# A change to a kernel

A Trainium2 kernel in raw Bass. Each change is traced through the code before it is run; then its result is given, and at the end why.

## The inputs

From the reference program:

~~~python
D_MODEL = 1024
BATCH = 1
SEQ = 256
DEPTH = 2
DEC_BATCH = 8
DEC_SEQ = 4
PAST_LEN = 2048
PAGE_SIZE = 128
N_MIXERS = 2
N_GLA_LAYERS = (DEPTH + 1) // 2
N_MLSTM_LAYERS = DEPTH // 2
N_DENSE_LAYERS = (DEPTH + 1) // 2
N_MOE_LAYERS = DEPTH // 2
QK_W = D_MODEL // 2
V_W = D_MODEL
GLA_HEADS = 4
GLA_DK = QK_W // GLA_HEADS
GLA_DV = V_W // GLA_HEADS
GLA_RANK = 16
GLA_TAU = 16.0
GLA_IN = 2 * QK_W + 2 * V_W + GLA_RANK
MLSTM_HEADS = 8
MLSTM_DK = QK_W // MLSTM_HEADS
MLSTM_DV = V_W // MLSTM_HEADS
GATE_CAP = 15.0
FORGET_BIAS = 3.0
MLSTM_IN = 2 * QK_W + 2 * V_W + 2 * MLSTM_HEADS
CHUNK = 64
D_FF = 2816
N_EXPERTS = 8
TOP_K = 2
D_FF_EXPERT = 3584
EPS = 1e-6
F32 = jnp.float32
kernel_name = 'gla_mlstm_hybrid_moe_decode_step'
~~~

The reference program's inputs, by name, type and shape:

~~~text
x_prompt: float32 [1, 256, 1024]
x_sample: float32 [8, 4, 1024]
state_gla_S: float32 [1, 8, 4, 128, 256]
state_mlstm_C: float32 [1, 8, 8, 64, 128]
state_mlstm_n: float32 [1, 8, 8, 64]
state_mlstm_m: float32 [1, 8, 8]
norm_mix: float32 [2, 1024]
norm_ffn: float32 [2, 1024]
norm_final: float32 [1024]
gla_w_in: float32 [1, 1024, 3088]
gla_w_a2: float32 [1, 16, 512]
gla_b_a: float32 [1, 512]
gla_g_norm: float32 [1, 4, 256]
gla_w_out: float32 [1, 1024, 1024]
mlstm_w_in: float32 [1, 1024, 3088]
mlstm_b_gate: float32 [1, 16]
mlstm_g_norm: float32 [1, 8, 128]
mlstm_w_out: float32 [1, 1024, 1024]
ffn_w_gu: float32 [1, 1024, 5632]
ffn_w_down: float32 [1, 2816, 1024]
moe_w_router: float32 [1, 1024, 8]
moe_b_router: float32 [1, 8]
moe_w_gu: float32 [1, 8, 1024, 7168]
moe_w_down: float32 [1, 8, 3584, 1024]
~~~

## The kernel

This version passes the check below. Parts that the changes do not touch are left out, as marked.

~~~python
from contextlib import ExitStack
import concourse.bass as bass
from concourse import mybir
F32 = mybir.dt.float32
F32R = mybir.dt.float32r
I32 = mybir.dt.int32
U32 = mybir.dt.uint32
ALU = mybir.AluOpType
ACT = mybir.ActivationFunctionType
AX_X = mybir.AxisListType.X
P = 128
D = 1024
KT = D // P
NP_, NB, NS = 256, 8, 4
NSM = NB * NS
T = NP_ + NSM
L = 64
NC = NP_ // L
TT = 3
TS = [(0, P), (P, P), (NP_, NSM)]
QK = 512
GH, GDV = 4, 256
MH, MDV = 8, 128
RANK = 16
# ... lines 25 to 27 left out
NE, FE = 8, 3584
# ... lines 29 to 43 left out
WIDE = 512
STEPS = FE // WIDE
HALF = KT // 2
# ... lines 47 to 55 left out
    for kt in range(KT):
# ... lines 57 to 127 left out
    for kt in range(KT):
        use(f"Mh{kt}", kt)
    for kt in range(KT):
# ... lines 131 to 138 left out
def trunk_kernel(nc, ins, outs):
    uses, static_turns = bank_plan()
    (y_p, y_s, S_p, C_p, n_p, m_p, S_s, C_s, n_s, m_s) = outs
    with ExitStack() as ctx:
        def sb(name, shape, dt=F32):
            return ctx.enter_context(nc.sbuf_tensor(name, shape, dt))
        def sem(name):
            return ctx.enter_context(nc.semaphore(name))
# ... lines 147 to 151 left out
        rbc = sb("rbc", [P, 2, T])
# ... lines 153 to 155 left out
        before = sb("before", [P, P])
# ... lines 157 to 170 left out
        par_rows = sb("par_rows", [52, P])
        par = sb("par", [P, 52])
        g_final = sb("g_final", [P, D])
        w_lr = sb("w_lr", [P, KT, RANK])
        w_gate = sb("w_gate", [P, KT, 2 * MH])
        w_a2 = sb("w_a2", [RANK, QK])
        w_rt = sb("w_rt", [P, KT, NE])
        b_rt = sb("b_rt", [P, NE])
        b_i = sb("b_i", [MH, 1])
        b_f = sb("b_f", [MH, 1])
        lr_sb = sb("lr_sb", [RANK, T])
        eb = sb("eb", [P, 4, NC + NB])
        rows = sb("rows", [MH, 10, T])
        m_chunk = sb("m_chunk", [MH, 3, NC + NB])
        a_tok = sb("a_tok", [P, TT, 2, MH])
        n_st = sb("n_st", [P, 2, 4])
        n_sm = sb("n_sm", [P, 4, NB])
# ... lines 188 to 195 left out
        st = sb("st", [P, 6, TT])
# ... lines 197 to 225 left out
        xtok = area(9216, TT, D)
# ... lines 227 to 232 left out
        o0 = area(4608, 8, T)
        sq0 = area(2304, 8, T)
        gate_r = area(6912, 8, T)
        v_tok = area(9216, TT, D)
        kz = area(12288, NC + 1, QK)
# ... lines 238 to 251 left out
        num = area(22144, MH, T)
# ... lines 253 to 259 left out
        ffp = rbc
# ... lines 261 to 270 left out
        h_tok = es("h_tok", [P, TT, D])
        x_acc = es("x_acc", [P, TT, D])
        sg = es("sg", [CAP, 2, WIDE])
        act = es("act", [CAP, WIDE])
        ye = es("ye", [CAP, D])
        selT = es("selT", [CAP, TT * P])
# ... lines 277 to 282 stand in the diff
        qz_zero = sem("qz_zero")
        slot_loaded = [sem(f"slot_loaded{s}") for s in range(RING)]
        fhi_ready = sem("fhi_ready")
# ... lines 286 to 299 left out
        inv_ready = sem("inv_ready")
        h_ready = sem("h_ready")
# ... lines 302 to 312 left out
        rowx_ready = sem("rowx_ready")
        f_ready = sem("f_ready")
        gated_ready = sem("gated_ready")
# ... lines 316 to 339 left out
        fmean_ready = sem("fmean_ready")
        finv_ready = sem("finv_ready")
# ... lines 342 to 348 stand in the diff
            return ring[:, s * SLOT:(s + 1) * SLOT], s
        def expert_slot(j):
# ... lines 351 to 363 left out
        def mixer_loads(l, w_in, w_out):
# ... lines 365 to 370 left out
            for c in range(D // COLS):
                yield v[:, :, c * COLS:(c + 1) * COLS], full(f"{l}w{2 * c + 1}")
        def ffn_loads():
            v = ins["ffn_w_gu"][0].rearrange("(t p) n -> p t n", p=P)
# ... lines 375 to 377 left out
            v = ins["ffn_w_down"][0].rearrange("(t p) n -> p t n", p=P)
            for c in range(D // COLS):
# ... lines 380 to 382 left out
        static_loads = [*mixer_loads("L0", ins["gla_w_in"], ins["gla_w_out"]), *ffn_loads(),
                        *mixer_loads("L1", ins["mlstm_w_in"], ins["mlstm_w_out"])]
        assert len(static_loads) == N_STATIC
# ... lines 386 to 393 left out
        assert len(expert_order) == PER
# ... lines 395 to 417 left out
            ac.wait_ge(*loop_full(TB, nth, i))
            ac.activation(aT_hi[:, :, :], psum[TB][:, 0:4 * CAP].rearrange("p (f c) -> p f c", f=4), ACT.Copy).then_inc(hi_ready, 1)
# ... lines 420 to 427 stand in the diff
                sp.dma_start(dst[:, 0:k * n].rearrange("p (k n) -> p k n", k=k), src).then_inc(slot_loaded[s], 16)
            w_gu, w_dn = ins["moe_w_gu"][0], ins["moe_w_down"][0]
            def load(e, j):
                kind, nth, x = expert_order[j]
                dst, s = expert_slot(j)
                if kind == "d":
                    r = nth * WIDE + x * 2 * P
                    src = w_dn[bass.ds(e, 1), r:r + 2 * P, :].rearrange("e (t p) n -> p (e t) n", p=P)
                else:
                    c = nth * WIDE + (FE if kind == "u" else 0)
                    src = w_gu[bass.ds(e, 1), x * HALF * P:(x + 1) * HALF * P, c:c + WIDE].rearrange("e (t p) n -> p (e t) n", p=P)
                out = dst.rearrange("p (k n) -> p k n", k=src.shape[1])
                sp.dma_start(out, src).then_inc(slot_loaded[s], 16)
            for j in range(PER):
                if j < RING:
                    sp.wait_ge(*static_loads[N_STATIC + j - RING][1])
                else:
                    sp.wait_ge(wlo_ready, j - RING + 1)
                load(0, j)
            def load_pass(i, e):
                for j in range(PER):
                    sp.wait_ge(wlo_ready, i * PER + (j - RING + 1))
                    load(e, j)
            with sp.Fori(1, NE - 1) as e:
                load_pass(e, e)
            sp.wait_ge(table_ready, 1)
            n_items = sp.value_load(tab_i[0:1, 15:16], min_val=NE, max_val=NE + MORE)
            with sp.Fori(NE - 1, n_items) as i:
                e = sp.value_load(tab_i[0:1, bass.ds(i, 1)], min_val=0, max_val=NE - 1)
                load_pass(i, e)
        @block.gpsimd
        def _(gp):
            made = [0]
            def c(ins_):
                made[0] += 1
                ins_.then_inc(const_ready, 1)
                gp.wait_ge(const_ready, made[0])
# ... lines 465 to 467 left out
            c(gp.memset(ident[:, :], 0.0))
            keep(ident[:, :], ALU.not_equal, [[-1, P]], 1, fill=1.0)
# ... lines 470 to 475 stand in the diff
            keep(causal[:, :], ALU.is_ge, [[1, P]], -1)
            keep(causal[:, :].rearrange("p (c t) -> p c t", c=2), ALU.is_ge, [[-L, 2], [0, L]], 1)
# ... lines 478 to 495 left out
            small = {"allow_small_or_imprecise_dtypes": True}
            c(gp.iota(slot_no[:, :], [[1, CAP]], 0, 0, **small))
            c(gp.iota(expert_no[:, :], [[1, NE]], 0, 0, **small))
            c(gp.iota(cand_e[:, :, :], [[0, 2], [1, NE]], 0, 0, **small))
            c(gp.iota(cand_skip[:, :, :], [[CAP, 2], [0, NE]], CAP, 0, **small))
            c(gp.iota(more_no[:, :], [[1, MORE]], 1, 0, **small))
            c(gp.memset(tab_pos[:, :], -BIG))
            c(gp.memset(tab_gate[:, :], 0.0))
            c(gp.memset(st[:, :, :], 1.0))
            assert made[0] == N_CONST, made[0]
            def load_S(b):
                gp.dma_start(Ss[:, b % 3], ins["state_gla_S"][0, b].rearrange("h k v -> k h v")).then_inc(S_loaded[b % 3], 16)
# ... lines 508 to 511 left out
            gp.wait_ge(*copied(f"L0up{NC - 1}a"))
            gp.wait_ge(*copied(f"L0up{NC - 1}b"))
# ... lines 514 to 524 left out
            def load_C(b):
                for a in range(2):
                    gp.dma_start(Cs[64 * a:64 * a + 64, b % 3], by_half(ins["state_mlstm_C"][0, b], a))\
# ... lines 528 to 533 left out
            gp.wait_ge(*copied(f"L1up{NC - 1}a"))
            gp.wait_ge(*copied(f"L1up{NC - 1}b"))
# ... lines 536 to 545 left out
            gp.wait_ge(norm_ready, NC)
            for a in range(2):
                gp.dma_start(n_p[0, 0].rearrange("(j a) k -> a k j", a=2)[a], n_st[64 * a:64 * a + 64, 0], allow_slow_non_contiguous=True).then_inc(small_stored, 16)
            gp.wait_ge(n_new_ready, 1)
            for a in range(2):
                for j in range(4):
                    gp.dma_start(n_s[0].rearrange("b (j a) k -> a j k b", a=2)[a, j], n_new[64 * a:64 * a + 64, j],
                                 allow_slow_non_contiguous=True).then_inc(small_stored, 16)
            gp.dma_start(m_s[0].rearrange("b h -> h b"), m_chunk[:, 1, NC:NC + NB], allow_slow_non_contiguous=True).then_inc(small_stored, 16)
            gp.dma_start(m_p[0, 0].rearrange("(h a) -> h a", a=1), m_chunk[:, 1, NC - 1:NC], allow_slow_non_contiguous=True).then_inc(small_stored, 16)
# ... lines 556 to 560 left out
        def _(pe):
            taken = [0]
            def begin(name):
                b, k = uses[name]
                if k:
                    pe.wait_ge(bank_free[b], k)
                return psum[b]
            def end(mm, name):
                mm.then_inc(bank_full[uses[name][0]], 1)
            def weights():
                i = taken[0]
                taken[0] += 1
# ... lines 573 to 599 stand in the diff
                pe.matmul(out, w_hi_, x_lo, start=False, stop=False, skip_group_check=True)
                return pe.matmul(out, w_lo_, x_hi, start=False, stop=last, skip_group_check=True)
            def dense_weights(k):
# ... lines 603 to 606 left out
            def tiles(names, src, n=KT):
                w = weights().rearrange("p (k n) -> p k n", k=n)
                for m, name in enumerate(names):
                    bk = begin(name)
                    end(rows_of(bk, w, src, m * P, n, P), name)
# ... lines 612 to 614 left out
            def values(l):
                for s in range(D // COLS):
                    w = weights().rearrange("p (k n) -> p k n", k=KT)
                    for tt, (t0, n) in enumerate(TS):
                        name = f"{l}v{s}{tt}"
                        bk = begin(name)
# ... lines 621 to 623 left out
                        end(mm, name)
            def values_ready(l):
                for tt in range(TT):
# ... lines 627 to 636 stand in the diff
            pe.wait_ge(*copied("L0lr"))
            for m in range(4):
                bk = begin(f"L0z{m}")
                end(pe.matmul(bk[:, 0:T], w_a2[:, m * P:(m + 1) * P], lr_sb[:, :], start=True, stop=True), f"L0z{m}")
            mixer_qk("L0", "k")
            values("L0")
            pe.wait_ge(kend_ready, 1)
            for tt, (t0, n) in enumerate(TS):
                bk = begin(f"L0kt{tt}")
                for h in range(GH):
                    mm = pe.transpose(bk[0:n, h * P:(h + 1) * P], kend[:, h, t0:t0 + n], ident[:, :])
                end(mm, f"L0kt{tt}")
            pe.wait_ge(qg_ready, 2)
            for tt, (t0, n) in enumerate(TS):
                if tt == 1:
                    r_pair("L0", 0)
                bk = begin(f"L0sc{tt}")
                for h in range(GH):
                    mm = pe.matmul(bk[0:n, h * n:(h + 1) * n], k0[:, h, t0:t0 + n], q0[:, h, t0:t0 + n], start=True, stop=True)
                end(mm, f"L0sc{tt}")
            def update(l, c):
                for half, x in enumerate("ab"):
                    name = f"{l}up{c}{x}"
                    bk = begin(name)
# ... lines 661 to 664 left out
                    end(mm, name)
            def update_sample(l, b, n_before):
                pe.wait_ge(kb_ready, n_before + b + 1)
                for half, x in enumerate("ab"):
                    name = f"{l}us{b}{x}"
                    bk = begin(name)
# ... lines 671 to 674 left out
                    end(mm, name)
            def own_part(tt, n, scores, names):
                per = 8 // len(names)
                for half, name in enumerate(names):
                    bk = begin(name)
# ... lines 680 to 683 left out
            def state_part(l, c, state, query, done):
                pe.wait_ge(*copied(f"{l}up{c - 1}a"))
                pe.wait_ge(*copied(f"{l}up{c - 1}b"))
                for half, x in enumerate("ab"):
# ... lines 688 to 693 left out
                    if done:
                        end(mm, name)
            def inter0(c, done):
                state_part("L0", c, lambda g: S0[:, c % 2, g // 2, (g % 2) * P:(g % 2 + 1) * P],
                           lambda g: q0[:, g // 2, c * L:(c + 1) * L], done)
            for tt in range(TT):
                pe.wait_ge(*copied(f"L0kt{tt}"))
            values_ready("L0")
            update("L0", 0)
            r_pair("L0", 2)
            update("L0", 1)
# ... lines 705 to 707 left out
            update("L0", 2)
            r_pair("L0", 4)
# ... lines 710 to 712 left out
            update("L0", 3)
            r_pair("L0", 6)
# ... lines 715 to 717 left out
            for b in range(NB):
# ... lines 719 to 724 left out
                if b == NB - 1:
                    end(mm, "L0o2")
                update_sample("L0", b, 0)
            bk = begin("L0ns")
            for g in range(8):
                pe.wait_ge(osq_ready, g // 2 + 1)
                mm = pe.matmul(bk[0:MH, 0:T], head_col[:, g // 2, :], sq0[:, g, :], start=(g == 0), stop=(g == 7))
            end(mm, "L0ns")
            pe.wait_ge(f_ready, 1)
# ... lines 734 to 742 stand in the diff
                    for m in range(2):
                        name = f"F{x}{2 * c + m}"
                        bk = begin(name)
# ... lines 746 to 751 left out
                        end(mm, name)
            pe.wait_ge(ffa_ready, FFT)
            for c in range(D // COLS):
                banks = [begin(f"Fw{2 * c + m}") for m in range(2)]
                for g, (f0, k) in enumerate(DG):
                    hi, lo = dense_weights(k)
                    for m in range(2):
                        o = slice(m * P, (m + 1) * P)
                        for f in range(k):
                            mm = three(banks[m][:, 0:T], hi[:, f, o], lo[:, f, o], ffa_hi[:, f0 + f, :], ffa_lo[:, f0 + f, :],
                                       f0 + f == 0, f0 + f == FFT - 1)
                        if g == 2:
                            end(mm, f"Fw{2 * c + m}")
                    if g < 2:
                        mm.then_inc(part_used, 1)
            norm(2, "L1ss")
            for a, name in enumerate(("L1gi", "L1gf")):
                bk = begin(name)
                end(rows_of(bk, w_gate, hT, MH * a, KT, MH), name)
            mixer_qk("L1", "q")
            mixer_qk("L1", "k")
            values("L1")
            pe.wait_ge(mexp_ready, 1)
            bk = begin("L1at")
            for tt, (t0, n) in enumerate(TS):
                for a, r in enumerate((2, 7)):
                    c = (2 * tt + a) * MH
                    mm = pe.transpose(bk[0:n, c:c + MH], rows[:, r, t0:t0 + n], ident[0:MH, 0:MH])
            end(mm, "L1at")
            for j in range(4):
                bk = begin(f"L1wb{j}")
                end(pe.matmul(bk[:, 0:T], pair_row[:, j, :], rows[:, 5, :], start=True, stop=True), f"L1wb{j}")
            for m in range(4):
                pe.wait_ge(*copied(f"L1k{m}"))
            for tt, (t0, n) in enumerate(TS):
                bk = begin(f"L1kt{tt}")
                for j in range(4):
                    mm = pe.transpose(bk[0:n, j * P:(j + 1) * P], k1[:, j, t0:t0 + n], ident[:, :])
                end(mm, f"L1kt{tt}")
            def decay_and_scores(tt, t0, n, parts, halves):
                per = MH // halves
                for kind in ("db", "sc"):
                    for hf in range(halves):
                        name = f"L1{kind}{tt}{parts[hf]}"
                        bk = begin(name)
# ... lines 797 to 821 left out
            def inter1(c, done):
# ... lines 823 to 826 left out
                state_part("L1", c, lambda g: C1[:, c % 2, g // 2, :], lambda g: qwz[:, g, c * L:(c + 1) * L], done)
            values_ready("L1")
            update("L1", 0)
            update("L1", 1)
            r_pair("L1", 4)
# ... lines 832 to 834 left out
            begin("L1den")
            den_own(0, 0, P, P1[:, 0])
            inter1(1, True)
            update("L1", 2)
# ... lines 839 to 843 left out
            update("L1", 3)
            r_pair("L1", 6)
# ... lines 846 to 849 left out
            pe.wait_ge(norm_ready, NC + 1)
            for g in range(MH):
                mm = pe.matmul(den[0:MH, NP_:T], head_col[:, g, :], qn[:, g, :], start=False, stop=True, skip_group_check=True)
            end(mm, "L1den")
            for b in range(NB):
# ... lines 855 to 860 left out
                if b == NB - 1:
                    end(mm, "L1o2")
                update_sample("L1", b, NB)
            bk = begin("L1ns")
# ... lines 865 to 867 left out
            end(mm, "L1ns")
            pe.wait_ge(f_ready, 2)
# ... lines 870 to 878 stand in the diff
                    mm = pe.matmul(bk[0:n, tt * NE:(tt + 1) * NE], hT[:, kt, t0:t0 + n], w_rt[:, kt, :],
                                   start=(kt == 0), stop=(kt == KT - 1))
                if tt == 0:
                    mm.then_inc(split_used, 1)
            end(mm, "Mlog")
            for c, src in (("h", hT), ("x", xT)):
                for kt in range(KT):
                    bk = begin(f"M{c}{kt}")
                    for tt, (t0, n) in enumerate(TS):
                        mm = pe.transpose(bk[0:n, tt * P:(tt + 1) * P], src[:, kt, t0:t0 + n], ident[:, :])
                    end(mm, f"M{c}{kt}")
            pe.wait_ge(chosen_ready, 1)
            bk = begin("Mrank")
# ... lines 892 to 897 left out
            end(mm, "Mrank")
# ... lines 899 to 907 left out
            def first_bank(half):
                begin(f"Mga{half}")
# ... lines 910 to 992 left out
        def _(ac):
            chain = [0]
            def step(ins_):
                chain[0] += 1
                ins_.then_inc(a_chain, 1)
                ac.wait_ge(a_chain, chain[0])
# ... lines 999 to 1003 left out
                ins_.then_inc(bank_free[uses[name][0]], 1)
            one, zero = one_col[:, 0:1], one_col[:, 1:2]
# ... lines 1006 to 1030 stand in the diff
                for kt in range(KT):
# ... lines 1032 to 1043 stand in the diff
                        name = f"{l}v{s}{tt}"
                        free(ac.activation(v_tok[0:n, tt, s * COLS:(s + 1) * COLS], take(name)[0:n, 0:COLS], ACT.Copy), name)
            def gate(l, m, func):
                free(ac.activation(gate_r[:, m, :], take(f"{l}r{m}")[:, 0:T], func, bias=zero), f"{l}r{m}")
            def output(l, o, tt):
                if tt < 2:
                    for half, x in enumerate("ab"):
                        name = f"{l}o{tt}{x}"
                        free(ac.activation(o[:, 4 * half:4 * half + 4, tt * P:(tt + 1) * P],
                                           take(name)[:, :].rearrange("p (g t) -> p g t", g=4), ACT.Copy), name)
# ... lines 1054 to 1061 stand in the diff
            for h in range(4):
                ac.wait_ge(abs_ready, h + 1)
                step(ac.activation(t2[:, h, :], t2[:, h, :], ACT.Exp, bias=zero, scale=-1.0))
                ac.activation(t2[:, h, :], t2[:, h, :], ACT.Ln, bias=one).then_inc(ln_ready, 1)
            for m in range(4):
                free(ac.activation(k0[:, m, :], take(f"L0k{m}")[:, 0:T], ACT.Copy, scale=float(P) ** -0.5), f"L0k{m}")
            ac.wait_ge(cum_ready, 6)
            ac.activation(t1[:, :, :], cum[:, :, :], ACT.Exp, bias=zero, scale=1 / TAU).then_inc(dec_ready, 1)
            ac.activation(t2[:, :, :], t2[:, :, :], ACT.Exp, bias=zero, scale=1 / TAU).then_inc(dec_ready, 1)
            ac.activation(eb[:, :, 0:NC], cum[:, :, L - 1:NP_:L], ACT.Exp, bias=zero, scale=1 / TAU).then_inc(dec_ready, 1)
            ac.activation(eb[:, :, NC:NC + NB], cum[:, :, NP_ + NS - 1:T:NS], ACT.Exp, bias=zero, scale=1 / TAU).then_inc(dec_ready, 1)
            ac.wait_ge(qg_ready, 1)
            ac.activation(t1[:, :, :], cum[:, :, :], ACT.Exp, bias=zero, scale=-1 / TAU).then_inc(dec_ready, 1)
            values("L0")
            for m in range(4):
                gate("L0", m, ACT.Silu)
            ac.wait_ge(qg_ready, 2)
            output("L0", o0, 0)
            for m in range(4, 8):
                gate("L0", m, ACT.Silu)
            output("L0", o0, 1)
            output("L0", o0, 2)
# ... lines 1084 to 1086 left out
            for h in range(GH):
                ac.activation(sq0[:, 2 * h:2 * h + 2, :], o0[:, 2 * h:2 * h + 2, :], ACT.Square, bias=zero).then_inc(osq_ready, 1)
# ... lines 1089 to 1096 left out
            ac.wait_ge(gated_ready, 8)
            for n in range(DENSE_SPLIT):
                first_bits(n)
            norm(1, "Fss", "L0w", "L0r7")
            for i in range(3):
                ac.wait_ge(S_stored[i], 16 * S_LOADS[i])
            for kt in range(KT):
                ac.wait_ge(h_ready, KT + kt + 1)
                ac.activation(h_hi[:, kt, :], hT[:, kt, :], ACT.Copy).then_inc(hhi_ready, 1)
            for f in range(FFT):
                if f >= 2:
                    ac.wait_ge(*copied(f"Fu{f - 2}"))
                free(ac.activation(ffg[:, f % 2, :], take(f"Fg{f}")[:, 0:T], ACT.Silu, bias=zero), f"Fg{f}")
# ... lines 1110 to 1114 left out
            norm(2, "L1ss", "Fw", f"Fu{FFT - 1}")
            ac.wait_ge(*copied("L1gf"))
            for r in range(2):
                ac.activation(rows[:, r, :], rows[:, r, :], ACT.Tanh, bias=zero[0:MH], scale=1 / CAPG).then_inc(tanh_ready, 1)
# ... lines 1119 to 1127 left out
            ac.activation(rows[:, 2, :], rows[:, 2, :], ACT.Ln, bias=one[0:MH]).then_inc(fln_ready, 1)
# ... lines 1129 to 1133 left out
            ac.activation(rows[:, 5:8, :], rows[:, 5:8, :], ACT.Exp, bias=zero[0:MH]).then_inc(mexp_ready, 1)
            values("L1")
            for tt, (t0, n) in enumerate(TS):
                ac.wait_ge(dmp_ready, tt + 1)
                v = dmp[0:n, :, 0:n]
                ac.activation(v, v, ACT.Exp, bias=zero[0:n]).then_inc(dexp_ready, 1)
# ... lines 1140 to 1146 left out
            gate("L1", 7, ACT.Sigmoid)
            output("L1", num, 1)
            output("L1", num, 2)
# ... lines 1150 to 1152 left out
            for h in range(MH):
                ac.activation(sq1[:, h, :], num[:, h, :], ACT.Square, bias=zero).then_inc(osq_ready, 1)
            head_norm(2)
            norm(3, "Mss", "L1w", "L1r7")
            ac.wait_ge(logit_ready, 1)
            ac.activation(pr[:, :, :], lg[:, :, :], ACT.Exp, bias=zero).then_inc(prob_ready, 1)
# ... lines 1159 to 1173 left out
            with ac.Fori(0, n_items) as i:
                for j in range(PER):
                    src, s = expert_slot(j)
                    ac.wait_ge(slot_loaded[s], i * (16 * PER // RING) + 16 * (loads_before(s) + j // RING + 1))
                    split_free(ac, j, i)
                    ac.activation(w_hi[:, j % SPLIT, :], src, ACT.Copy).then_inc(whi_ready, 1)
# ... lines 1180 to 1183 left out
                    if due and due[0] == "g" and due[2] == 1:
# ... lines 1185 to 1188 left out
                        ac.activation(sg[:, t % 2, :], psum[b][0:CAP, :], ACT.Silu, bias=zero[0:CAP]).then_inc(bank_free[b], 1)
# ... lines 1190 to 1197 left out
            for b in (MB, TB):
                ac.wait_ge(*loop_before(b, 3, n_items))
            for tt, (t0, n) in enumerate(TS):
# ... lines 1201 to 1208 stand in the diff
                ac.dma_start(dst, x_acc[0:n, tt, :]).then_inc(out_stored, 16)
            ac.wait_ge(out_stored, 48)
        @block.vector
        def _(ve):
            chain = [0]
            def step(ins_):
                chain[0] += 1
                ins_.then_inc(v_chain, 1)
                ve.wait_ge(v_chain, chain[0])
# ... lines 1218 to 1223 left out
            def free_step(ins_, name):
                free(ins_, name)
                ve.wait_ge(*copied(name))
# ... lines 1227 to 1232 stand in the diff
            def norm(i, name):
                free(ve.tensor_scalar(rbc[:, 0, :], take(name)[:, 0:T], 1.0 / D, EPS, ALU.mult, ALU.add), name)
                ve.wait_ge(inv_ready, i + 1)
                polish(rbc[:, 0, :], rbc[:, 1, :], rbc[:, 0, :], step)
                g0 = [0, 16, 8, 24][i]
                for kt in range(KT):
                    stt(hT[:, kt, :], xT[:, kt, :], par[:, g0 + kt:g0 + kt + 1], rbc[:, 1, :], ALU.mult, ALU.mult)\
                        .then_inc(h_ready, 1)
# ... lines 1241 to 1244 left out
            def over_heads(m, n):
                p = m.shape[0]
                return m.unsqueeze(1).broadcast_to([p, n, m.shape[1]])
            def sample_keys(l, b, n_before):
                if b >= 2:
                    ve.wait_ge(*full(f"{l}us{b - 2}b"))
                ve.tensor_scalar(kb[:, b % 2, :], kz[0:NSM, NC, :], batch_of[:, b:b + 1], None, ALU.mult).then_inc(kb_ready, 1)
            def gated(l, o, heads, tiles_, g0):
                for h in range(heads):
# ... lines 1254 to 1256 left out
                        ins_ = stt(o[:, g, :], o[:, g, :], par[:, g0 + g:g0 + g + 1], bk[:, 0:T], ALU.mult, ALU.mult)
                    free_step(ins_, f"{l}nb{h}")
                    for a in range(tiles_):
# ... lines 1260 to 1271 stand in the diff
            for h in range(4):
                ve.wait_ge(ln_ready, h + 1)
                step(stt(t1[:, h, :], t1[:, h, :], 0.0, t2[:, h, :], ALU.min, ALU.subtract))
                ve.tensor_tensor_scan(cum[:, h, :], going[:, :], t1[:, h, :], 0.0, ALU.mult, ALU.add).then_inc(cum_ready, 1)
            ve.wait_ge(cum_ready, 4)
            def chunks(t):
                a, n, _ = t.shape
                return ((t[:, :, 0:NP_].rearrange("p h (c t) -> p h c t", c=NC),
                         t[:, :, L - 1:NP_:L].unsqueeze(3).broadcast_to([a, n, NC, L])),
                        (t[:, :, NP_:T].rearrange("p h (c t) -> p h c t", c=NB),
                         t[:, :, NP_ + NS - 1:T:NS].unsqueeze(3).broadcast_to([a, n, NB, NS])))
# ... lines 1283 to 1299 left out
            free_step(ve.tensor_copy(kz[0:NSM, NC, :], take("L0kt2")[0:NSM, :]), "L0kt2")
# ... lines 1301 to 1305 left out
            sample_keys("L0", 0, 0)
            sample_keys("L0", 1, 0)
            for c in range(NC):
# ... lines 1309 to 1319 left out
            for b in range(NB):
                ve.wait_ge(S_loaded[b % 3], 16 * (b // 3 + 1))
                for half, x in enumerate("ab"):
                    name = f"L0us{b}{x}"
                    bk = take(name)
                    for a in range(2):
                        h = 2 * half + a
                        ins_ = stt(Ss[:, b % 3, h, :], Ss[:, b % 3, h, :], eb[:, h, NC + b:NC + b + 1], bk[:, a * 256:(a + 1) * 256],
                                   ALU.mult, ALU.add)
                    free(ins_, name)
                if b + 2 < NB:
                    sample_keys("L0", b + 2, 0)
# ... lines 1332 to 1337 stand in the diff
            ve.tensor_copy(m_chunk[:, 2, 0:1], rows[:, 2, 0:1]).then_inc(bank_free[uses["L0ns"][0]], 1)
            gated("L0", o0, GH, 2, 36)
            def last_bits(n):
# ... lines 1341 to 1346 left out
            norm(1, "Fss")
# ... lines 1348 to 1360 left out
            for c in range(D // COLS):
# ... lines 1362 to 1366 left out
            norm(2, "L1ss")
            free(ve.tensor_scalar(rows[:, 0, :], take("L1gi")[0:MH, 0:T], b_i[:, 0:1], None, ALU.add), "L1gi")
            free(ve.tensor_scalar(rows[:, 1, :], take("L1gf")[0:MH, 0:T], b_f[:, 0:1], None, ALU.add), "L1gf")
            ve.wait_ge(tanh_ready, 2)
            step(ve.tensor_scalar(rows[:, 0:2, :], rows[:, 0:2, :], CAPG, None, ALU.mult))
            stt(rows[:, 2, :], rows[:, 1, :], -1.0, rows[:, 1, :], ALU.mult, ALU.max).then_inc(fabs_ready, 1)
            ve.wait_ge(fln_ready, 1)
            step(stt(rows[:, 1, :], rows[:, 1, :], 0.0, rows[:, 2, :], ALU.min, ALU.subtract))
            step(ve.tensor_tensor_scan(rows[:, 3, :], going[0:MH, :], rows[:, 1, :], 0.0, ALU.mult, ALU.add))
            step(ve.tensor_tensor(rows[:, 2, :], rows[:, 0, :], rows[:, 3, :], ALU.subtract))
            step(ve.tensor_tensor_scan(rows[:, 8, :], drop[:, :], rows[:, 2, :], 0.0, ALU.add, ALU.max))
            def last_of(r, prompt):
                return rows[:, r, L - 1:NP_:L] if prompt else rows[:, r, NP_ + NS - 1:T:NS]
            step(ve.memset(m_chunk[:, 0, 0:1], 0.0))
            step(ve.tensor_tensor_scan(m_chunk[:, 1, 0:NC], last_of(8, True), last_of(3, True), 0.0, ALU.max, ALU.add))
            step(ve.tensor_copy(m_chunk[:, 0, 1:NC], m_chunk[:, 1, 0:NC - 1]))
            step(ve.tensor_tensor(m_chunk[:, 1, NC:NC + NB], last_of(8, False), m_chunk[:, 0, NC:NC + NB], ALU.max))
            step(ve.tensor_tensor(m_chunk[:, 1, NC:NC + NB], m_chunk[:, 1, NC:NC + NB], last_of(3, False), ALU.add))
            def both(out, x, y, op):
                for t0, t1_, c0, n in ((0, NP_, 0, NC), (NP_, T, NC, NB)):
                    w = (t1_ - t0) // n
                    ins_ = ve.tensor_tensor(rows[:, out, t0:t1_].rearrange("p (c t) -> p c t", c=n),
                                            rows[:, x, t0:t1_].rearrange("p (c t) -> p c t", c=n),
                                            y(c0, n).unsqueeze(2).broadcast_to([MH, n, w]), op)
# ... lines 1391 to 1449 left out
            ve.tensor_tensor(n_new[:, :, :], n_new[:, :, :], n_inc[:, :, NC:NC + NB], ALU.add).then_inc(n_new_ready, 1)
# ... lines 1451 to 1475 left out
            ve.tensor_copy(m_chunk[:, 2, 0:1], m_chunk[:, 1, 0:1]).then_inc(norm_ready, 1)
# ... lines 1477 to 1491 left out
            ve.tensor_scalar(rows[:, 0, :], rows[:, 0, :], 1.0 / MDV, EPS, ALU.mult, ALU.add).then_inc(mean_ready, 1)
            ve.wait_ge(mean_ready, 2)
            ve.wait_ge(rowx_ready, 2)
            polish(rows[:, 0, :], rows[:, 1, :], rows[:, 2, :], step)
            ve.tensor_tensor(rows[:, 0, :], rows[:, 1, :], rows[:, 9, :], ALU.mult).then_inc(f_ready, 1)
# ... lines 1497 to 1515 left out
            ve.tensor_tensor(lg[:, :, :], lg[:, :, :], spread(st[:, 0, :]), ALU.subtract).then_inc(logit_ready, 1)
# ... lines 1517 to 1593 left out
            with ve.Fori(0, n_items) as i:
                for j in range(PER):
                    src, s = expert_slot(j)
# ... lines 1597 to 1625 left out
            ve.tensor_scalar(st[:, 4, :], st[:, 4, :], 1.0 / D, EPS, ALU.mult, ALU.add).then_inc(fmean_ready, 1)
            ve.wait_ge(fmean_ready, 1)
            ve.wait_ge(finv_ready, 1)
# ... lines 1629 to 1638 left out
def kernel(**inputs):
# ... lines 1640 to 1644 left out
    arrays, ins, outs = {}, {}, []
    for name in _INS:
        a = _np.ascontiguousarray(inputs[name])
        arrays[f"in_{name}_dram"] = a
        ins[name] = nc.dram_tensor(f"in_{name}_dram", a.shape, _mybir.dt.from_np(a.dtype), kind="ExternalInput").ap()
    for i, shape in enumerate(_OUTS):
        outs.append(nc.dram_tensor(f"out_{i}_dram", shape, _mybir.dt.float32, kind="ExternalOutput").ap())
# ... lines 1652 to 1654 left out
~~~

## The check

Each version is built for the chip and then run in the instruction-level simulator with its race detector on. The run must end, and the outputs must be finite and agree with the reference within bounds. A version can fail by a data race, a semaphore race, a deadlock, NaN or inf, wrong values, a read of memory that it has not written, or a refusal by the build. The simulator fills memory that was never written with NaN and refuses most reads of bytes that still belong to an earlier tile. The race detector takes semaphore waits and drains, with what follows from them, as order. Queue order serves between TensorE's matmuls and transposes, except in the row-tile case below; on another engine it does not order a compute instruction's write after an earlier compute instruction's read, whatever the distance. It also counts as data races, when nothing orders them, two engines on one PSUM bank and 32-partition quadrant, reads included; two matmuls from different row tiles of one tiling mode into one bank and quadrant; and two Pool instructions in which different Q7 cores both read or both write the same 16 partitions, the cores being counted from each operand's start partition. A wait on an engine's compute instruction covers its earlier compute instructions. Most reads of SBUF or PSUM bytes last written under another tensor's name are refused, padding included.

## Change 1, to the kernel above

~~~diff
--- before.py
+++ after.py
@@ -277,6 +277,7 @@
         sel = es("sel", [P, TT, CAP])
         selg = es("selg", [P, TT, CAP])
         const_ready = sem("const_ready")
+        par_loaded = sem("par_loaded")
         small_loaded = sem("small_loaded")
         x_loaded = sem("x_loaded")
         kz_zero = sem("kz_zero")
@@ -342,7 +343,8 @@
         out_ready = sem("out_ready")
         out_stored = sem("out_stored")
         N_CONST = 36
-        N_SMALL = 16 * 22
+        N_FIRST = 5
+        N_SMALL = 16 * 17
         S_LOADS = [3, 3, 2]
         def slot(i):
             s = i % RING
@@ -420,8 +422,28 @@
         block = ctx.enter_context(nc.Block())
         @block.sync
         def _(sp):
+            def small(dst, src, done=small_loaded):
+                sp.dma_start(dst, src, allow_slow_non_contiguous=True).then_inc(done, 16)
+            small(par_rows[0:16, :], ins["norm_mix"].rearrange("l (t p) -> (l t) p", p=P), par_loaded)
+            small(par_rows[16:32, :], ins["norm_ffn"].rearrange("l (t p) -> (l t) p", p=P), par_loaded)
+            small(par_rows[32:36, :], ins["gla_b_a"].rearrange("l (t p) -> (l t) p", p=P), par_loaded)
+            small(par_rows[36:44, :], ins["gla_g_norm"].rearrange("l h (t p) -> (l h t) p", p=P), par_loaded)
+            small(par_rows[44:52, :], ins["mlstm_g_norm"].rearrange("l h p -> (l h) p"), par_loaded)
             for i, (src, _) in enumerate(static_loads):
                 dst, s = slot(i)
+                if i == 3:
+                    small(w_lr[:, :, :], ins["gla_w_in"][0, :, 3072:3088].rearrange("(t p) n -> p t n", p=P))
+                    small(w_gate[:, :, :], ins["mlstm_w_in"][0, :, 3072:3088].rearrange("(t p) n -> p t n", p=P))
+                    small(w_a2[:, :], ins["gla_w_a2"][0])
+                    small(w_rt[:, :, :], ins["moe_w_router"][0].rearrange("(t p) n -> p t n", p=P))
+                    small(b_rt[:, :], ins["moe_b_router"].broadcast_to([P, NE]))
+                    small(g_final[:, :], ins["norm_final"].rearrange("(a n) -> a n", a=1).broadcast_to([P, D]))
+                    small(b_i[:, :], ins["mlstm_b_gate"][0, 0:MH].rearrange("(h a) -> h a", a=1))
+                    small(b_f[:, :], ins["mlstm_b_gate"][0, MH:2 * MH].rearrange("(h a) -> h a", a=1))
+                    small(m_chunk[:, 0, NC:NC + NB], ins["state_mlstm_m"][0].rearrange("b h -> h b"))
+                    for a in range(2):
+                        for j in range(4):
+                            small(n_sm[64 * a:64 * a + 64, j, :], ins["state_mlstm_n"][0].rearrange("b (j a) k -> a j k b", a=2)[a, j])
                 if i >= RING:
                     sp.wait_ge(*static_loads[i - RING][1])
                 k, n = src.shape[1], src.shape[2]
@@ -470,6 +492,7 @@
             c(gp.memset(ones[:, :], 1.0))
             c(gp.memset(one_col[:, 0:1], 1.0))
             c(gp.memset(one_col[:, 1:2], 0.0))
+            assert made[0] == N_FIRST
             c(gp.memset(before[:, :], 1.0))
             keep(before[:, :], ALU.is_gt, [[1, P]], -1)
             c(gp.memset(causal[:, :], 1.0))
@@ -573,27 +596,30 @@
                 s, n = slot(i)
                 pe.wait_ge(slot_loaded[n], 16 * (i // RING + 1))
                 return s
-            pe.wait_ge(const_ready, N_CONST)
+            pe.wait_ge(const_ready, N_FIRST)
             pe.wait_ge(x_loaded, 48)
             for kt in range(KT):
                 bk = begin(f"x{kt}")
                 for tt, (t0, n) in enumerate(TS):
                     mm = pe.transpose(bk[:, t0:t0 + n], xtok[0:n, tt, kt * P:(kt + 1) * P], ident[0:n, 0:n])
                 end(mm, f"x{kt}")
-            pe.wait_ge(small_loaded, N_SMALL)
+            pe.wait_ge(par_loaded, 16 * 5)
             bk = begin("par")
             end(pe.transpose(bk[:, 0:52], par_rows[:, :], ident[0:52, 0:52]), "par")
+            normed = [None]
             def norm(i, name):
                 bk = begin(name)
                 for kt in range(KT):
                     pe.wait_ge(sq_ready, KT * i + kt + 1)
                     mm = pe.matmul(bk[:, 0:T], ones[:, :], hT[:, kt, :], start=(kt == 0), stop=(kt == KT - 1))
                 end(mm, name)
-                if i != 1:
-                    pe.wait_ge(h_ready, KT * (i + 1))
+                normed[0] = i
             def rows_of(bk, w, src, c, n, m):
                 for kt in range(n):
+                    if normed[0] is not None:
+                        pe.wait_ge(h_ready, KT * normed[0] + kt + 1)
                     mm = pe.matmul(bk[0:m, 0:T], w[:, kt, c:c + m], src[:, kt, :], start=(kt == 0), stop=(kt == n - 1))
+                normed[0] = None
                 return mm
             def three(out, w_hi_, w_lo_, x_hi, x_lo, first, last):
                 pe.matmul(out, w_hi_, x_hi, start=first, stop=False, skip_group_check=True)
@@ -627,10 +653,21 @@
                     pe.wait_ge(*copied(f"{l}v{D // COLS - 1}{tt}"))
             def r_pair(l, m):
                 tiles([f"{l}r{m}", f"{l}r{m + 1}"], hT)
-            def out_proj(l, src):
-                for m in range(0, 8, 2):
+            def out_proj(l, src, n_before):
+                w = weights().rearrange("p (k n) -> p k n", k=KT)
+                banks = [begin(f"{l}w{m}") for m in range(2)]
+                for kt in range(KT):
+                    pe.wait_ge(gated_ready, n_before + kt + 1)
+                    for m in range(2):
+                        mm = pe.matmul(banks[m][:, 0:T], w[:, kt, m * P:(m + 1) * P], src[:, kt, :],
+                                       start=(kt == 0), stop=(kt == KT - 1))
+                        if kt == KT - 1:
+                            end(mm, f"{l}w{m}")
+                for m in range(2, 8, 2):
                     tiles([f"{l}w{m}", f"{l}w{m + 1}"], src)
             norm(0, "L0ss")
+            pe.wait_ge(const_ready, N_CONST)
+            pe.wait_ge(small_loaded, N_SMALL)
             bk = begin("L0lr")
             end(rows_of(bk, w_lr, hT, 0, KT, RANK), "L0lr")
             mixer_qk("L0", "q")
@@ -734,9 +771,9 @@
             for h in range(GH):
                 bk = begin(f"L0nb{h}")
                 end(pe.matmul(bk[:, 0:T], head_row[:, h, :], rows[:, 0, :], start=True, stop=True), f"L0nb{h}")
-            pe.wait_ge(gated_ready, 8)
-            out_proj("L0", o0)
+            out_proj("L0", o0, 0)
             norm(1, "Fss")
+            normed[0] = None
             for c in range(FBLK):
                 for x in "gu":
                     hi, lo = dense_weights(KT)
@@ -870,9 +907,9 @@
             for h in range(MH):
                 bk = begin(f"L1nb{h}")
                 end(pe.matmul(bk[:, 0:T], head_row[:, h, :], rows[:, 0, :], start=True, stop=True), f"L1nb{h}")
-            pe.wait_ge(gated_ready, 16)
-            out_proj("L1", num)
+            out_proj("L1", num, 8)
             norm(3, "Mss")
+            pe.wait_ge(h_ready, 4 * KT)
             bk = begin("Mlog")
             for tt, (t0, n) in enumerate(TS):
                 for kt in range(KT):
@@ -1006,25 +1043,6 @@
             for tt in range(2):
                 ac.dma_start(xtok[:, tt, :], ins["x_prompt"][0, tt * P:(tt + 1) * P, :]).then_inc(x_loaded, 16)
             ac.dma_start(xtok[0:NSM, 2, :], ins["x_sample"].rearrange("b t d -> (b t) d")).then_inc(x_loaded, 16)
-            def small(dst, src):
-                ac.dma_start(dst, src, allow_slow_non_contiguous=True).then_inc(small_loaded, 16)
-            small(par_rows[0:16, :], ins["norm_mix"].rearrange("l (t p) -> (l t) p", p=P))
-            small(par_rows[16:32, :], ins["norm_ffn"].rearrange("l (t p) -> (l t) p", p=P))
-            small(par_rows[32:36, :], ins["gla_b_a"].rearrange("l (t p) -> (l t) p", p=P))
-            small(par_rows[36:44, :], ins["gla_g_norm"].rearrange("l h (t p) -> (l h t) p", p=P))
-            small(par_rows[44:52, :], ins["mlstm_g_norm"].rearrange("l h p -> (l h) p"))
-            small(w_lr[:, :, :], ins["gla_w_in"][0, :, 3072:3088].rearrange("(t p) n -> p t n", p=P))
-            small(w_gate[:, :, :], ins["mlstm_w_in"][0, :, 3072:3088].rearrange("(t p) n -> p t n", p=P))
-            small(w_a2[:, :], ins["gla_w_a2"][0])
-            small(w_rt[:, :, :], ins["moe_w_router"][0].rearrange("(t p) n -> p t n", p=P))
-            small(b_rt[:, :], ins["moe_b_router"].broadcast_to([P, NE]))
-            small(g_final[:, :], ins["norm_final"].rearrange("(a n) -> a n", a=1).broadcast_to([P, D]))
-            small(b_i[:, :], ins["mlstm_b_gate"][0, 0:MH].rearrange("(h a) -> h a", a=1))
-            small(b_f[:, :], ins["mlstm_b_gate"][0, MH:2 * MH].rearrange("(h a) -> h a", a=1))
-            small(m_chunk[:, 0, NC:NC + NB], ins["state_mlstm_m"][0].rearrange("b h -> h b"))
-            for a in range(2):
-                for j in range(4):
-                    small(n_sm[64 * a:64 * a + 64, j, :], ins["state_mlstm_n"][0].rearrange("b (j a) k -> a j k b", a=2)[a, j])
             def norm(i, name, source, readers):
                 if readers:
                     ac.wait_ge(*full(readers))
@@ -1032,12 +1050,10 @@
                     ac.wait_ge(*copied(f"{source}{kt}"))
                     ac.activation(hT[:, kt, :], xT[:, kt, :], ACT.Square, bias=zero).then_inc(sq_ready, 1)
                 ac.wait_ge(*copied(name))
-                step(ac.activation(rbc[:, 1, :], rbc[:, 0, :], ACT.Ln, bias=zero))
-                ac.activation(rbc[:, 1, :], rbc[:, 1, :], ACT.Exp, bias=zero, scale=-0.5).then_inc(inv_ready, 1)
+                ac.activation(rbc[:, 1, :], rbc[:, 0, :], ACT.Sqrt, bias=zero).then_inc(inv_ready, 1)
             def head_norm(n):
                 ac.wait_ge(mean_ready, n)
-                step(ac.activation(rows[:, 1, :], rows[:, 0, :], ACT.Ln, bias=zero[0:MH]))
-                ac.activation(rows[:, 1, :], rows[:, 1, :], ACT.Exp, bias=zero[0:MH], scale=-0.5).then_inc(rowx_ready, 1)
+                ac.activation(rows[:, 1, :], rows[:, 0, :], ACT.Sqrt, bias=zero[0:MH]).then_inc(rowx_ready, 1)
             def values(l):
                 for s in range(D // COLS):
                     for tt, (t0, n) in enumerate(TS):
@@ -1054,8 +1070,9 @@
                 else:
                     name = l + "o2"
                     free(ac.activation(o[:, :, NP_:T], take(name)[:, 0:8 * NSM].rearrange("p (g t) -> p g t", g=8), ACT.Copy), name)
+            ac.wait_ge(const_ready, N_FIRST)
+            norm(0, "L0ss", "x", None)
             ac.wait_ge(const_ready, N_CONST)
-            norm(0, "L0ss", "x", None)
             free(ac.activation(lr_sb[:, :], take("L0lr")[0:RANK, 0:T], ACT.Copy), "L0lr")
             for m in range(4):
                 free(ac.activation(q0[:, m, :], take(f"L0q{m}")[:, 0:T], ACT.Copy), f"L0q{m}")
@@ -1201,8 +1218,7 @@
                 ac.activation(h_tok[0:n, tt, :], x_acc[0:n, tt, :], ACT.Square, bias=zero[0:n],
                               accum_out=st[0:n, 4, tt:tt + 1]).then_inc(fsq_ready, 1)
             ac.wait_ge(fmean_ready, 1)
-            step(ac.activation(st[:, 5, :], st[:, 4, :], ACT.Ln, bias=zero))
-            ac.activation(st[:, 5, :], st[:, 5, :], ACT.Exp, bias=zero, scale=-0.5).then_inc(finv_ready, 1)
+            ac.activation(st[:, 5, :], st[:, 4, :], ACT.Sqrt, bias=zero).then_inc(finv_ready, 1)
             for tt, (t0, n) in enumerate(TS):
                 ac.wait_ge(out_ready, tt + 1)
                 dst = y_p[0, t0:t0 + n, :] if tt < 2 else y_s.rearrange("b t d -> (b t) d")
@@ -1227,6 +1243,7 @@
             def stt(out, a, s, b, op0, op1):
                 return ve.scalar_tensor_tensor(out=out, in0=a, scalar=s, in1=b, op0=op0, op1=op1)
             def polish(x, y, t, last):
+                step(ve.reciprocal(y, y))
                 step(stt(t, x, -0.5, y, ALU.mult, ALU.mult))
                 step(ve.tensor_tensor(t, t, y, ALU.mult))
                 last(stt(y, t, 1.5, y, ALU.add, ALU.mult))
@@ -1260,12 +1277,12 @@
                         g = tiles_ * h + a
                         ve.wait_ge(*copied(f"{l}r{g}"))
                         ve.tensor_tensor(o[:, g, :], o[:, g, :], gate_r[:, g, :], ALU.mult).then_inc(gated_ready, 1)
-            ve.wait_ge(const_ready, N_CONST)
             for kt in range(KT):
                 free(ve.tensor_copy(xT[:, kt, :], take(f"x{kt}")[:, 0:T]), f"x{kt}")
             free_step(ve.tensor_copy(par[:, :], take("par")[:, 0:52]), "par")
+            norm(0, "L0ss")
+            ve.wait_ge(const_ready, N_CONST)
             ve.wait_ge(small_loaded, N_SMALL)
-            norm(0, "L0ss")
             for h in range(4):
                 free_step(ve.tensor_scalar(t1[:, h, :], take(f"L0z{h}")[:, 0:T], par[:, 32 + h:33 + h], None, ALU.add), f"L0z{h}")
                 stt(t2[:, h, :], t1[:, h, :], -1.0, t1[:, h, :], ALU.mult, ALU.max).then_inc(abs_ready, 1)
@@ -1332,6 +1349,7 @@
             ve.tensor_scalar(rows[:, 0, :], take("L0ns")[0:MH, 0:T], 1.0 / GDV, EPS, ALU.mult, ALU.add).then_inc(mean_ready, 1)
             ve.wait_ge(mean_ready, 1)
             ve.wait_ge(rowx_ready, 1)
+            step(ve.reciprocal(rows[:, 1, :], rows[:, 1, :]))
             step(stt(rows[:, 2, :], rows[:, 0, :], -0.5, rows[:, 1, :], ALU.mult, ALU.mult))
             step(ve.tensor_tensor(rows[:, 2, :], rows[:, 2, :], rows[:, 1, :], ALU.mult))
             stt(rows[:, 0, :], rows[:, 2, :], 1.5, rows[:, 1, :], ALU.add, ALU.mult).then_inc(f_ready, 1)
~~~

### Trace

1. Hunks in order.
 - New semaphore `par_loaded`.
 - `N_FIRST = 5`; `N_SMALL` goes from 16*22 to 16*17.
 - The sync queue takes over the small loads: five into `par_rows` on `par_loaded` at the start, the rest on `small_loaded` at `i == 3`.
 - Pool gets an assert of 5 after `one_col`.
 - TensorE waits 5 constants, then `par_loaded` 80. `norm` loses its `h_ready` wait, `rows_of` gains per-`kt` waits, and `out_proj` interleaves its first two banks. The `N_CONST` and `small_loaded` waits move after `norm(0)`.
 - ScalarE loses its small loads, swaps Ln+Exp for one Sqrt in `norm`, `head_norm` and the final norm, and starts `norm(0)` after 5 constants.
 - VectorE gains `reciprocal` in `polish` and in the L0 head norm; its constant and small waits move after `norm(0)`.

2. Do the load counts match? On `par_loaded`: 0:16, 16:32, 32:36, 36:44, 44:52 are five loads, 80, equal to `16 * 5`, and they cover all 52 rows. On `small_loaded`: w_lr, w_gate, w_a2, w_rt, b_rt, g_final, b_i, b_f and m_chunk are 9, plus 2*4 of `n_sm`, giving 17 and 272. Each printed wait asks for the full total. The DMA page of the Trainium skill says an intermediate value of a shared count does not tell which DMA landed; no printed wait uses one.

3. Can the sync queue stall before the small loads? Trips 0, 1, 2 load slots. At trip 3 the smalls are issued before that trip's `if i >= RING` test. A stall needs a wait on trip 2 or earlier, so RING of 2 or less: then slot 0's consumer lies behind TensorE's `small_loaded` wait, a cycle. RING's line is left out. With RING 3 or more, the smalls precede the first possible wait and nothing blocks them. No printed line shows a RING below 3.

4. Is the constant count 5 right, and are the early readers covered? Printed: memset `ident` 1, `keep` 2, `ones` 3, `one_col[:, 0:1]` 4, `one_col[:, 1:2]` 5. The body of `keep` is left out; with one `c(...)` per call the assert holds. Pool waits for each instruction before the next, so value 5 means those five. TensorE before its second wait uses `ident` (x and par transposes) and `ones` (the L0ss sums). ScalarE's `norm(0)` uses `zero`, constant 5. VectorE's early copies and `norm(0)` use immediates, `par`, `rbc` and `xT`. All are covered.

5. Does VectorE, now without a first constant wait, read something too soon? `take("x0")` waits on a full bank, and TensorE filled it after 5 constants and `x_loaded` 48. `par` is copied by `free_step`, which waits for its own completion before `norm(0)` reads `par[:, 0:8]` as scalars. The first `b_rt`, `n_sm` or `m_chunk` style read on a printed line comes after the moved `small_loaded` wait. On TensorE, `w_lr` is read after its own `small_loaded` wait, and `w_a2` later still. Closed by the two moved waits.

6. Do the `h_ready` waits reach every reader of `hT`? Norm 0: `normed` is 0; `rows_of` for L0lr waits 1, 2, ..., 8 before the matmul of each `kt`, then clears `normed`. Later q and k tiles follow on TensorE after the wait for 8. Norm 1: `normed[0] = None`; the dense products read `h_hi`, produced by ScalarE after `h_ready` KT+kt+1, as before. Norm 2: `rows_of` for L1gi waits 17 to 24. Norm 3: explicit wait of 32 before Mlog; `normed` stays 3, and a later wait on it would already be met. VectorE overwrites squares in `hT` only after `take(name)` of the completed sum group, so the `ones` matmuls have finished reading.

7. Does `out_proj` deadlock or corrupt a sum? It takes one weight slot, begins w0 and w1, then for kt=0 waits gated 1 and writes both banks; kt=3 waits 4; kt=7 waits 8 and ends w0, then w1. For L1 the waits are 9 to 16. `gated` increments at g = `tiles_ * h + a`: 4 heads by 2 in L0, 8 by 1 in L1, so g runs 0..7 in order and count kt+1 does mean tile kt; the increment sits on the second write, the multiply by `gate_r`.
 Could `begin` wait on a bank still holding an nb product? It may, but VectorE frees nb banks inside `gated`, after all nb matmuls were issued, and waits only for `copied(r)`, whose producers are earlier. No cycle.
 Two open groups would clash only in one bank: the PSUM page says a `first_mm` clears a whole bank's bits in its quadrants. The assignment of w0 and w1 is in left-out lines; were they one bank, `begin` of w1 would wait for w0's release. No printed line puts them together.
 The weight slot is released by `full(...w{2 * c + 1})`, that is w1, which still ends last.

8. Is the new arithmetic right? ScalarE gives y = sqrt(x). `polish` makes y = 1/y, then t = -0.5*x*y, t = t*y, y = (t+1.5)*y, one Newton step toward x^-0.5. In `norm`, t and x are the same `rbc[:, 0, :]`, overwritten elementwise after ScalarE's read, which `inv_ready` orders. The L0 head norm is written out by hand, and the diff adds its own reciprocal; L1 calls `polish`. The final norm's use of `st[:, 5, :]` is in left-out lines after `finv_ready`; printed lines do not say whether it goes through `polish`. If it does, the reciprocal is there. Zero denominators do not arise: EPS is added, and `st` is preset to 1.0.

9. Do the new or shortened neighbours leave a same-engine hazard? Each reciprocal is inside `step`, so the next VectorE read waits for it, as the VectorE page demands for a read after write. ScalarE loses a `step` between its two operations; only one operation remains, so there is no intermediate read. That lost wait also covered earlier Squares: after `norm(0)`, ScalarE's next work takes L0lr, reached through TensorE, `h_ready`, VectorE and `inv_ready`, which the Sqrt increments. The L0 head norm returns through `gated_ready` 8, L1 through `copied(L1w)`, the Mss norm through `logit_ready`, the final one through `out_ready`. Each chain carries Sqrt's completion back.

10. Are operands legal? The Sqrt inputs and outputs are SBUF fp32 with a `[P, 1]` or `[MH, 1]` bias; the reciprocals are in-place SBUF on VectorE, which the ScalarE page itself recommends. The small loads are plain copies, fp32 to fp32 on their destinations, now on another hardware queue. `broadcast_to` appears only as a source, which a DMA may repeat.

11. Weighing. The riskiest new access is TensorE's `src[:, kt, :]` in `out_proj` while VectorE still writes later tiles; `pe.wait_ge(gated_ready, n_before + kt + 1)` closes it. What remains open rests on unseen lines: RING, the w0/w1 banks, and the final `polish`. Should one of them go wrong, the first two would hang and the last would give wrong values. No printed line shows a fault, so the forecast is that the version passes.

Verdict before the run: it passes the check (chance of passing: 87 in 100).

### Result

The version passed the check.

## Why change 1 passed

A near version deadlocked:

~~~text
DeadlockException: Deadlock detected!
simulate(): machine quiescent with 9 timeline(s) still parked — deadlock:
  The program has branches, so an instruction said to be still to come may never run.
  Core 0: PE is stuck at I-1229 (Matmult, kernel.py:608): par_loaded (Sem101) is 64 and must be >= 80. Everything found on this core that adds to it has run; SP I-55 (DMACopy, kernel.py:426) is the last in program order.
  Core 0: DVE is stuck at I-6299 (TensorCopy, kernel.py:1282): bank_full7 (Sem130) is 0 and must be >= 1. PE I-1229 (Matmult, kernel.py:608) would add 1, but PE is stuck at it; 43 more instructions would add to it.
[cut]
~~~

From that version to this one:

~~~diff
--- before.py
+++ after.py
@@ -429,5 +429,5 @@
             small(par_rows[32:36, :], ins["gla_b_a"].rearrange("l (t p) -> (l t) p", p=P), par_loaded)
             small(par_rows[36:44, :], ins["gla_g_norm"].rearrange("l h (t p) -> (l h t) p", p=P), par_loaded)
-            small(par_rows[44:52, :], ins["mlstm_g_norm"].rearrange("l h p -> (l h) p"))
+            small(par_rows[44:52, :], ins["mlstm_g_norm"].rearrange("l h p -> (l h) p"), par_loaded)
             for i, (src, _) in enumerate(static_loads):
                 dst, s = slot(i)
~~~

`par_rows` is now filled by five sync-queue loads counted on `par_loaded`, and TensorE reads the tile after `pe.wait_ge(par_loaded, 16 * 5)`. A DMA adds 16 to its semaphore (DMA page), so the wait needs 80. All five `small(par_rows...)` calls pass `par_loaded`. The other loads are nine plus eight, 17 × 16 = 272, which equals `N_SMALL`.

The easiest break is the optional argument `done=small_loaded`: a call that omits it adds to the other count. The near version differs only there, on `par_rows[44:52, :]`. Its `par_loaded` therefore got four increments, the message's 64 against 80, with everything found that adds to it already run. TensorE stuck at I-1229; by its place in the code that is the `par` transpose. VectorE's I-6299 stuck on `bank_full7`, which I-1229 would raise.

The near version would have put 18 × 16 = 288 on `small_loaded`, so its 272 wait could be met with one load still out. No run reached that wait. The deciding rule is that a wait passes only once its semaphore has been raised to at least the count it names. It comes from the code and the message, with the 16 per DMA from the DMA page.

On a chip. No chip run of this version is shown, and a pass in the simulator leaves that open.

The trace in hindsight. Step 2 decided it: it counted five `par_loaded` loads to 80 and 17 others to 272, the very tally the near version broke.

Step 7 is false at "after all nb matmuls were issued" and "waits only for copied(r)". By `free_step`, VectorE frees each nb bank after that head's own use, without waiting for the later heads' nb products, and also waits `copied(name)` for that bank. The absence of a cycle stands.

Steps 3, 7 and 8 left RING, the w0/w1 banks and the final `polish` open on left-out lines. The pass shows none of them breaks this run, though it prints none of those lines. Step 4 also rested on the left-out body of `keep`; its build assert passed. The trace named no second fault.

To carry over. When loads are split between two semaphores through a helper with a default semaphore argument, recount the calls that pass each semaphore and compare 16 times each count with its wait.
